# A change to a kernel

A Trainium2 kernel in raw Bass. Each change is traced through the code before it is run; then its result is given, and at the end why.

## The inputs

From the reference program:

~~~python
D_MODEL = 1024
BATCH = 1
SEQ = 256
DEPTH = 2
N_MIXERS = 2
HEAD_DIM = 64
N_HEADS = D_MODEL // HEAD_DIM
MIX_WIDTH = N_HEADS * HEAD_DIM
N_KV_A = max(1, N_HEADS // 8)
N_KV_B = max(1, N_HEADS // 4)
WINDOW = 128
MOBA_BLOCK = 256
MOBA_TOPK = 3
MOBA_Q_CHUNK = 16
ROPE_THETA = 10000.0
NORM_EPS = 1e-5
NEG = -1e30
N_LAYERS_A = (DEPTH + 1) // 2
N_LAYERS_B = DEPTH // 2
IN_A = 2 * MIX_WIDTH + 2 * N_KV_A * HEAD_DIM
IN_B = 2 * MIX_WIDTH + 2 * N_KV_B * HEAD_DIM
N_ATTN_HEADS = 8
N_KV_HEADS = 2
GQA_GROUP = N_ATTN_HEADS // N_KV_HEADS
ATTN_WIDTH = N_ATTN_HEADS * HEAD_DIM
KV_WIDTH = N_KV_HEADS * HEAD_DIM
ROPE_DIM = HEAD_DIM // 4
ROPE_THETA_2 = 500000.0
DILATED_PATTERNS = ((128, 1), (512, 4), (2048, 16))
ATTN_BLOCK = 128
SSM_HEAD_DIM = 64
SSM_HEADS = 16
SSM_INNER = SSM_HEADS * SSM_HEAD_DIM
SSM_GROUPS = 2
D_STATE = 128
CONV_WIDTH = 4
CHUNK = 128
CONV_CH = SSM_INNER + 2 * SSM_GROUPS * D_STATE
MIX_WIDTH_2 = ATTN_WIDTH + SSM_INNER
Q_END = ATTN_WIDTH
def setup_inputs(seed=0):
    out = dict(first_inputs(seed))
    for name, value in second_inputs(seed + 1).items():
        if name != "x":
            out[name + "_2"] = value
    return out
def setup_inputs(seed=0):
    import zlib
    import numpy as np
    out = dict(_drawn_inputs(seed))
    spreads = {}
    factors = {'norm_g': 4.859,
     'conv_b_2': 4.152,
     'ssm_norm_2': 2.849,
     'norm_ffn_2': 3.151,
     'final_norm_2': 2.86}
    for name, (base, spread) in spreads.items():
        noise = np.random.default_rng([zlib.crc32(name.encode()), seed]).standard_normal(out[name].shape)
        drawn = base * np.exp(spread * noise) if base else spread * noise
        out[name] = __import__('jax').numpy.asarray(drawn.astype(out[name].dtype))
    for name, factor in factors.items():
        out[name] = (out[name] * factor).astype(out[name].dtype)
    return out
~~~

## The kernel

This version passes the check below. Parts that the changes do not touch are left out, as marked.

~~~python
import math
from contextlib import ExitStack
import numpy as np
import concourse.bass as bass
from concourse import mybir
F32 = mybir.dt.float32
F32R = mybir.dt.float32r
BF16 = mybir.dt.bfloat16
I32 = mybir.dt.int32
ALU = mybir.AluOpType
ACT = mybir.ActivationFunctionType
AXX = mybir.AxisListType.X
S, D, P = 256, 1024, 128
M = S // P
KD = D // P
HD = 64
NEG = -1e30
BIG = 3e38
EPS = 1e-5
SCALE = HD ** -0.5
FF = 2816
KF = FF // P
# ... lines 23 to 29 left out
RAW, SPLIT = 3, 3
ANGLES_AT = (("rest", 10), ("chunk", 11), ("rest", 11), ("chunk", 12))
SINE_AT, TABLES_AT, ALOG_AT = 13, 21, 18
POOL_SPLITS = 6
POOL_BOTH = (2, 3)
AHEAD = 2
FIRST_ROWS_AT = 4
# ... lines 37 to 42 stand in the diff
QC = 3 * P
C_ID, C_U, C_CT = 0, P, 2 * P
C_COS, C_SIN, C_INV = C_CT + QC, C_CT + QC + 2 * HD, C_CT + QC + 4 * HD
C_KEEP = C_INV + 8
# ... lines 47 to 50 left out
def constants():
# ... lines 52 to 57 left out
    mult = [(d >= 0) * ((d <= 128).astype(np.float32) + (d % 4 == 0) + (d % 16 == 0)) for d in delta]
    for i, x in enumerate(mult):
# ... lines 60 to 72 left out
    for n, per in enumerate(seen):
        for i, x in enumerate(per):
# ... lines 75 to 77 left out
    for part in range(3):
        c[32 * part:32 * part + 32, C_SEL:] = np.eye(32)
    return c
class Step:
    def __init__(self, kind, i, *, loads=None, outs=None, needs=None, first=None, last=None, size=None,
                 buf=None, before=None, src=None, dst=None, k0=None, m=None, n=None, u=None, g=None, j=None,
                 t=None, q=None, bank=None, banks=None, obank=None, block=None, gain=None, added=None,
                 of=None, what=None, rstd=None, att=None, head=None, pair=None, half=None, p=None, pv=None,
                 oev=None, den=None, es=None, z=None, nkv=None, dt=None, kind_of=None, ev=None, rope=None,
# ... lines 87 to 92 stand in the diff
        self.bank, self.banks, self.obank, self.block = bank, banks, obank, block
        self.m, self.n, self.u, self.g, self.j, self.t, self.q, self.mg = m, n, u, g, j, t, q, mg
        self.gain, self.added, self.of, self.what, self.rstd = gain, added, of, what, rstd
        self.att, self.head, self.pair, self.half, self.p, self.pv = att, head, pair, half, p, pv
# ... lines 97 to 100 left out
class Bank:
    def __init__(self, at, before):
        self.at, self.before, self.freed = at, before, None
class Schedule:
    def __init__(self):
        self.steps, self.count, self.blocks, self.banks = [], {}, [], []
        self.parts, self.quarters, self.gains = 0, [], []
        self.soon, self.filled, self.added, self.turned, self.oturned = [], {}, {}, {}, {}
# ... lines 109 to 111 left out
    def step(self, kind, **of):
        s = Step(kind, self.count.get(kind, 0), **of)
        self.count[kind] = s.i + 1
        s.low_later = self.low_later
        self.steps.append(s)
        return s
    def bank(self):
        n = len(self.banks)
        b = Bank(n % NSCR, self.banks[n - NSCR] if n >= NSCR else None)
        assert b.before is None or b.before.freed is not None, "a bank is taken before it is freed"
        self.banks.append(b)
        return b
# ... lines 124 to 134 left out
    def chunk(self, loads, outs, needs, first, last, beside=()):
        order = [(b, wd, ts, m) for b, wd, ts in outs for m in range(M)]
        s = self.step("chunk", loads=loads, outs=order, needs=needs, first=first, last=last,
                      size=sum(x[0] for x in loads))
        self.goes_on(beside)
        assert self.step("rest", of=s).i == s.i
        if last:
            for b, _, _, m in order[:-1]:
                self.parts += 1
                b["ready"][m] = ("part", self.parts)
            order[-1][0]["ready"][M - 1] = ("chunk_tensor", s.i + 1)
        return s
    def two_chunks(self, pair, by_rows, beside, between):
        made = []
        for last, (loads, outs, needs) in enumerate(pair):
            order = [(b, wd, ts, m) for b, wd, ts in outs for m in range(M)]
            if by_rows:
                order = [order[0], order[2], order[1], order[3]]
            made.append(self.step("chunk", loads=loads, outs=order, needs=needs, first=False, last=bool(last),
                                  size=sum(x[0] for x in loads)))
        a, b = made
        a.due, b.due = [(a.i + AHEAD, 0)], [(a.i + AHEAD, 1)]
        for f in beside:
            f()
        self.step("rest", of=a).due = [(b.i + AHEAD, 0)]
        for f in between:
            f()
        self.step("rest", of=b).due = [(b.i + AHEAD, 1)]
        for o, _, _, m in b.outs[:-1]:
            self.parts += 1
# ... lines 165 to 170 stand in the diff
        self.quarters.append(None)
        return s
    def turn(self, src, dst, k0, m):
        b = self.bank()
        s = self.step("turn", src=src, dst=dst, k0=k0, m=m, bank=b)
        b.freed = (s, "vector")
# ... lines 177 to 180 left out
    def gain(self, src):
        if src is not None:
            self.loaded += 1
        g = {"src": src, "i": len(self.gains), "loaded": self.loaded, "users": [], "made": None}
        self.gains.append(g)
        return g
def attention(sc, n):
    a = sc.att
    quads = a["heads"] // 4
    if n:
        next(s for s in reversed(sc.steps) if s.kind in ("chunk", "rest")).low_waits = True
    by_vector, by_scalar = (BY_VECTOR, FLIP_BY_SCALAR) if quads == 4 else (BY_VECTOR_H, FLIP_BY_SCALAR_H)
    if 2 <= n <= quads + 1:
# ... lines 194 to 196 left out
        b.freed = (o, PARTS[o.kind][0])
# ... lines 198 to 209 left out
        sc.last_pv4 = a["pv"][-1]
# ... lines 211 to 221 left out
def add(sc, block, n, m):
    block["evac"][m] = sc.added[n, m] = sc.step("added", n=n, m=m, block=block)
# ... lines 224 to 227 left out
    sc.filled[n, m] = s
def turn_x(sc, n, *ms):
    for m in ms or range(M):
        sc.turned[n, m] = sc.turn(sc.filled[n, m], "x", 4 * n, m)
# ... lines 232 to 234 left out
    b.freed = (s, "vector")
    return s
def first_split(sc, of):
    sc.turned[of.n, of.m] = sc.step("first_split", of=of, n=of.n, m=of.m)
# ... lines 239 to 243 left out
    sc.rstd = sc.step("newton", what=what, before=a)
# ... lines 245 to 260 left out
        sc.rstd = sc.step("newton", what="both", before=a)
# ... lines 262 to 267 left out
def project_chunk(sc, w, cols, ks, block, first, last, beside=(), then=()):
# ... lines 269 to 274 left out
def halves(sc, w, cols, a=(), b=(), c=()):
# ... lines 276 to 279 left out
def out_product(sc, w, kt, beside, mid=False):
    sc.low_later = False
# ... lines 282 to 318 left out
        bk.freed = (s, "scalar")
# ... lines 320 to 324 left out
        bk.freed = (s, "scalar")
# ... lines 326 to 336 left out
        b.freed = (s, "vector")
# ... lines 338 to 340 left out
        sc.oturned[half, s.m] = sc.step("split_o", att=a, half=half, m=s.m, of=s)
# ... lines 342 to 346 left out
        sc.prob_readers, sc.last_pv4 = [None] * 4, None
    return a
def mixer_ab(sc, which, w_in, w_out, nkv, mid=False):
# ... lines 350 to 367 left out
        bk.freed = (s, "scalar")
# ... lines 369 to 371 left out
    sc.low_later = True
# ... lines 373 to 381 left out
        sc.gain_now = sc.gain(None)
# ... lines 383 to 391 left out
def hybrid(sc, layer, w, last_gain):
# ... lines 393 to 401 left out
        bk.freed = (s, "vector")
# ... lines 403 to 407 left out
    def back(j):
        b1, b2 = sc.bank(), sc.bank()
        s = sc.step("xback", j=j, banks=(b1, b2), conv=scan["silu", j + 1], sums=scan["sums"])
        b1.freed = b2.freed = (s, "scalar")
        scan["xback", j] = s
    def bback():
        b1, b2 = sc.bank(), sc.bank()
        s = sc.step("bback", banks=(b1, b2), conv=scan["silu", 0])
        b1.freed = b2.freed = (s, "scalar")
# ... lines 417 to 420 left out
        bk.freed = (scan["sums"], "vector")
# ... lines 422 to 424 left out
        bk.freed = (s, "scalar")
# ... lines 426 to 435 left out
        yb.freed = (y, "vector")
# ... lines 437 to 459 left out
        before = scan.get(f"soft{n - 1}")
        scan[f"soft{n}"] = sc.step(f"soft{n}", layer=layer, ev=ev, before=before)
    sc.low_later = True
# ... lines 463 to 486 left out
        sc.gain_now = sc.gain(("norm_ffn", layer))
# ... lines 488 to 496 left out
        for half in range(2):
# ... lines 498 to 507 left out
    sc.gain_now = sc.gain(last_gain)
    b0, b1 = sc.block(512), sc.block(512)
# ... lines 510 to 513 left out
    for j in range(KF // 2 - 2):
        if j == 1:
            hturn += [sc.turn(x, "h", 2 * x.u, 0) for x in pend]
        sc.chunk(*down(j), j == 0, False)
    ends = [down(KF // 2 - 2), down(KF // 2 - 1)]
    if layer == 0:
        def first_block_ends():
            for m in range(M):
                add(sc, b0, 0, m)
                times_gain(sc, 0, m)
        sc.two_chunks(ends, False, [first_block_ends], [lambda: turn_x(sc, 0, 0)])
        add(sc, b1, 1, 0)
        turn_x(sc, 0, 1)
        times_gain(sc, 1, 0)
        add(sc, b1, 1, 1)
        times_gain(sc, 1, 1)
        norm_goes_on(sc, False)
    else:
        def summed(n, m):
            add(sc, (b0, b1)[n], n, m)
            sc.step("square", n=n, m=m, added=sc.added[n, m])
        def scaled(n, m):
            return sc.step("scaled", n=n, m=m, gain=sc.gain_now)
        def first_rows_end():
            summed(0, 0)
            summed(1, 0)
            scaled(0, 0)
# ... lines 541 to 555 stand in the diff
    sc = Schedule()
    bk = sc.bank()
    s = sc.step("columns", bank=bk)
    bk.freed = (s, "vector")
# ... lines 560 to 576 left out
    sc.gain_now = sc.gain(("norm_g", 1))
# ... lines 578 to 580 left out
    hybrid(sc, 1, w["h"][1], ("final", 0))
    return sc
def due(s):
    if s.kind == "second_weights":
        return [(1, s.i)]
    if s.due is not None:
        return s.due
    if s.i < 2:
        return {("chunk", 0): [], ("rest", 0): [(2, 0)],
                ("chunk", 1): [(2, 1), (3, 0)], ("rest", 1): [(3, 1)]}[s.kind, s.i]
    return [(s.i + AHEAD, 0 if s.kind == "chunk" else 1)]
def half_of(c, half):
    return slice(half * c.size // 2, (half + 1) * c.size // 2)
PARTS = {
    "chunk": ("tensor", "scalar", "vector", "gpsimd"), "columns": ("tensor", "vector"), "first_turn": ("tensor", "vector"), "first_split": ("scalar", "vector"), "gained": ("vector",), "turn": ("tensor", "scalar", "vector"),
    "taps": ("tensor", "scalar"), "mid_gain": ("vector",), "square": ("scalar",), "row_square": ("scalar",), "meansq": ("vector", "gpsimd"), "newton": ("vector",), "added": ("vector",),
# ... lines 597 to 600 left out
    "flip4": ("tensor", "vector"), "scalar_flip4": ("tensor", "scalar"), "pv4": ("tensor",),
    "oev4": ("scalar",), "vector_oev4": ("vector",),  "sink": ("vector", "scalar"), "den": ("vector",), "gate": ("gpsimd",),
    "turn_gate": ("tensor", "vector"), "split_o": ("scalar", "vector"), "pool_rope": ("gpsimd",),
    "soft1": ("vector", "scalar"), "soft2": ("vector", "scalar"), "soft3": ("vector",),
# ... lines 605 to 611 stand in the diff
    def w3(ap):
        return ap.rearrange("(k p) n -> p k n", p=P)
    w = {"in_a": w3(t["w_in_a"][0]), "in_b": w3(t["w_in_b"][0]), "out0": w3(t["w_out"][0]), "out1": w3(t["w_out"][1]),
         "h": [{"in": w3(t["w_in_2"][i]), "out": w3(t["w_out_2"][i]), "gate": w3(t["w_gate_2"][i]),
                "up": w3(t["w_up_2"][i]), "down": w3(t["w_down_2"][i])} for i in range(2)]}
    sc = build_schedule(w)
    chunks = [s for s in sc.steps if s.kind == "chunk"]
# ... lines 619 to 621 left out
    def at(name, shape, dt, where=None):
        size = math.prod(shape[1:]) * (2 if dt == BF16 else 4)
        size = -(-size // 32) * 32
        if where is None:
# ... lines 626 to 629 left out
        return nc.alloc_sbuf_tensor_at(name, shape, dt, offset=where), where + size
    def keep(name, shape, dt=F32):
        return at(name, shape, dt)[0]
    at.end = 0
    h = keep("h", [P, M, D])
    xT = [keep("xT_hi", [P, KD, S], F32R), keep("xT_lo", [P, KD, S], F32R)]
    oT = [keep("oT_hi", [P, 12, S], F32R), keep("oT_lo", [P, 12, S], F32R)]
    warm, _ = at("warm", [P, 512], BF16, place[0] - 2 * 12 * S * 4)
    gain_rows8, _ = at("gain_rows8", [KD, P], F32, place[0] - 2 * 12 * S * 4 + 1024)
    gain_cols, _ = at("gain_cols", [P, KD], F32, place[0] - 2 * 12 * S * 4 + 1536)
    first_x = [at(f"first_x{i}", [P, 512], F32, place[0] - 2 * 12 * S * 4 + 2048 * (i + 1))[0] for i in range(4)]
    raw = [keep(f"raw{i}", [P, CH]) for i in range(RAW)]
    hi = [keep(f"hi{i}", [P, CH], F32R) for i in range(SPLIT)]
    lo = [keep(f"lo{i}", [P, CH], F32R) for i in range(SPLIT)]
    quarter = [keep(f"quarter{i}", [P, 512]) for i in range(2)]
    gains = keep("gains", [P, D])
    cst = keep("cst", [P, C_KEEP])
    masks = keep("masks", [P, 2 * QC + P + 32], BF16)
    csum = keep("csum", [P, P], BF16)
# ... lines 649 to 655 stand in the diff
    power = keep("power", [P, 2])
    posi = keep("posi", [P, M], I32)
    posf = keep("posf", [P, M])
    trig = keep("trig", [P, M, 2, 16])
    sinks = keep("sinks", [P, 2, 16])
    small = keep("small", [P, 2, 3, 16])
    taps = keep("taps", [P, 10 * NCT])
    convw = taps[:, 0:8 * NCT].rearrange("p (l t c) -> p l t c", l=2, t=4)
    convb = taps[:, 8 * NCT:10 * NCT].rearrange("p (l c) -> p l c", l=2)
    shift = keep("shift", [P, 16, M])
    esink = keep("esink", [P, 16, M])
    dens = keep("dens", [P, 8, M])
    totals = keep("totals", [P, 16, M])
# ... lines 669 to 671 left out
    hT = []
    end = base
    for i in range(2):
        x, end = at(f"hT{i}", [P, KF, S], F32R, end)
        hT.append(x)
    sil = []
    for i in range(2):
        x, end = at(f"silu_gate{i}", [P, M, UPW], F32, end)
        sil.append(x)
    scaled, _ = at("scaled", [P, M, D], F32, end)
    result, _ = at("result", [P, M, D], F32, base)
# ... lines 683 to 685 left out
        def put(name, shape, dt=F32, where=None):
# ... lines 687 to 741 left out
    turns, _ = at("trig_stage3", [P, M, 2, 8], F32, e)
    mid_rows = [at(f"mid_row{i}", [P, D], F32, A["q_at"] + 4 * D * i)[0] for i in range(2)]
    assert max(place[0], at.end) <= 229344, (place[0], at.end)
    psum = [nc.alloc_psum_tensor(f"bank{i}", [P, 512], F32) for i in range(8)]
    sem = {}
    for kind, who in PARTS.items():
        for e in who:
            sem[kind, e] = nc.alloc_semaphore(f"{kind}_{e}")
    raw_in = [nc.alloc_semaphore(f"raw_in{i}") for i in range(RAW)]
    part_done = nc.alloc_semaphore("part_done")
# ... lines 752 to 767 left out
    out_done = [nc.alloc_semaphore(f"out_done{m}") for m in range(M)]
    chain = {e: nc.alloc_semaphore(f"chain_{e}") for e in ("vector", "scalar", "gpsimd")}
    links = {"vector": 0, "scalar": 0, "gpsimd": 0}
    def ended(eng, step, who):
        eng.wait_ge(sem[step.kind, who], step.i + 1)
    def freed(eng, bank):
        if bank.before is not None:
            step, who = bank.before.freed
            ended(eng, step, who)
        return psum[4 + bank.at]
    def ready(eng, block, m):
        name, v = block["ready"][m]
        eng.wait_ge(part_done if name == "part" else sem["chunk", "tensor"], v)
# ... lines 781 to 785 left out
    def split_done(eng, i, half):
        if (i, half) in sc.pool_splits:
            eng.wait_ge(sem["chunk", "gpsimd"], sc.pool_splits.index((i, half)) + 1)
        else:
            eng.wait_ge(sem["chunk", "vector"], 2 * i + half + 1 - sum(x < (i, half) for x in sc.pool_splits))
    def split_low(engine, c, half):
        r, cols = c.i % SPLIT, half_of(c, half)
# ... lines 793 to 812 left out
    def _(sp):
        with nc.allow_non_contiguous_dma("small rows and weights by columns"):
            x = t["x"][0].rearrange("(m p) d -> p m d", p=P)
            def first_rows(m):
                sp.dma_start(h[:, m, 0:512], x[:, m, 0:512]).then_inc(x_first[m], 16)
            first_rows(0)
            sp.dma_start(cst[:, 0:P], t["cst"][:, 0:P]).then_inc(const_in, 16)
            def load(c):
# ... lines 821 to 824 left out
                off = 0
# ... lines 826 to 840 left out
                for n, (size, (wt, c0, cw, ks)) in enumerate(c.loads):
# ... lines 842 to 844 left out
                    else:
                        full = c.size // len(ks)
                        dst = slot[:, 0:c.size].rearrange("p (k n) -> p k n", n=full)[:, :, off:off + cw]
                        off += cw
                    sp.dma_start(dst, src).then_inc(raw_in[c.i % RAW], 16)
            def load_small():
                sp.dma_start(posi[:, :], t["positions_2"][0].rearrange("(m p) -> p m", p=P)).then_inc(small_in, 16)
                for n, name in enumerate(("dt_bias_2", "a_log_2", "d_skip_2")):
                    sp.dma_start(small[:, :, n, :], t[name].partition_broadcast(P)).then_inc(small_in, 16)
                sp.dma_start(taps_in[0:8 * NCT, :], t["conv_w_2"].rearrange("l t (c p) -> (l t c) p", p=P))\
                   .then_inc(small_in, 16)
                sp.dma_start(taps_in[8 * NCT:10 * NCT, :], t["conv_b_2"].rearrange("l (c p) -> (l c) p", p=P))\
                   .then_inc(small_in, 16)
            load(chunks[0])
            sp.dma_start(h[:, :, 512:D], x[:, :, 512:D]).then_inc(x_in, 16)
            load(chunks[1])
            load(chunks[2])
            for s in sc.steps:
                if s.kind == "chunk" and s.i + RAW < len(chunks):
                    load(chunks[s.i + RAW])
                if s.kind == "chunk" and s.i == SMALL_AT:
                    load_small()
            for n in range(2):
                sp.wait_ge(sem["result", "scalar"], n + 1)
# ... lines 869 to 875 stand in the diff
        def transpose(out, in_):
            return nc.tensor.transpose(out, in_, ident)
        def warmed(n):
            for _ in range(n):
                nc.tensor.matmul(psum[3][:, :], warm[:, 0:P], warm[:, :], start=True, stop=True)
        pe.wait_ge(warm_up, 1)
        warmed(6)
        for s in sc.steps:
            if s.kind == "columns":
                pe.wait_ge(const_in, 16)
                pe.wait_ge(columns_in, 16)
                nc.tensor.transpose(freed(pe, s.bank)[:, 0:KD], gain_rows8[:, :], cst[0:KD, C_ID:C_ID + KD])\
                  .then_inc(sem["columns", "tensor"], 1)
            if s.kind == "first_turn":
                pe.wait_ge(x_in if s.n else x_first[s.m], 16)
                bank = freed(pe, s.bank)
# ... lines 892 to 899 left out
            if s.kind in ("chunk", "rest"):
                c, half = (s, 0) if s.kind == "chunk" else (s.of, 1)
                for x in c.needs[half]:
                    ended(pe, x, "vector")
                if half == 0 and c.i:
                    split_done(pe, c.i, 0)
                src = {"x": xT, "o": oT, "h": hT}
# ... lines 907 to 912 stand in the diff
                    bank = psum[2 * b["pair"] + m]
                    for i, (name, k, off) in enumerate(ts):
                        if half == 0 and n == 0:
                            if c.i == 0 and i % 2 == 0:
# ... lines 917 to 919 left out
                            elif 2 * i == len(ts):
                                split_done(pe, c.i, 1)
                        still = [x[:, k, m * P:(m + 1) * P] for x in src[name]]
                        for j, (a, mv) in enumerate(((0, hi), (0, lo), (1, hi))):
# ... lines 924 to 930 stand in the diff
                    last.then_inc(sem["chunk", "tensor"], 1)
            elif s.kind == "turn":
                ended(pe, s.src, PARTS[s.src.kind][-1])
                bank = freed(pe, s.bank)
# ... lines 935 to 939 left out
            elif s.kind == "taps":
                pe.wait_ge(small_in, 16 * NSMALL)
                n = 10 * NCT
                nc.tensor.transpose(freed(pe, s.bank)[:, 0:n], taps_in[0:n, :], cst[0:n, C_ID:C_ID + n])\
                  .then_inc(sem["taps", "tensor"], 1)
            elif s.kind == "turn_k":
                B = A if s.rope.kind_of != "h" else Hb
                ended(pe, s.rope, "vector")
                bank = freed(pe, s.bank)
# ... lines 949 to 953 left out
            elif s.kind == "turn_q":
                B = A if s.rope.kind_of != "h" else Hb
                ended(pe, s.rope, PARTS[s.rope.kind][-1])
                bank = freed(pe, s.bank)
# ... lines 958 to 1069 left out
            elif s.kind == "off":
# ... lines 1071 to 1073 left out
                nc.tensor.matmul(bank[:, :], Hb["cross"][:, s.g, :], Hb["xgd"][:, s.g * 512:(s.g + 1) * 512],
                                 start=True, stop=True).then_inc(sem["off", "tensor"], 1)
    @blk.scalar
    def _(act):
        def split(c, half):
# ... lines 1079 to 1082 left out
            if half == 0 and c.i >= SPLIT:
                act.wait_ge(sem["chunk", "tensor"], c.i - SPLIT + 1)
            cols = half_of(c, half)
            nc.scalar.activation(hi[c.i % SPLIT][:, cols], raw[c.i % RAW][:, cols], ACT.Copy)\
              .then_inc(sem["chunk", "scalar"], 1)
        def done(ins, s):
            ins.then_inc(sem[s.kind, "scalar"], 1)
        def piece(k):
            cw = chunks[0].size // 4
            cols = slice(k * cw, (k + 1) * cw)
            act.wait_ge(raw_first[k] if k < 3 else raw_in[0], 16)
            nc.scalar.activation(hi[0][:, cols], raw[0][:, cols], ACT.Copy)\
              .then_inc(sem["chunk", "scalar"] if k % 2 else first_hi, 1)
        def load_masks():
            act.dma_start(sinks[:, 0, :], t["sinks_a"][0].partition_broadcast(P)).then_inc(sinks_in, 16)
            act.dma_start(stage[:, :], t["cst"][:, C_KEEP:C_ALL]).then_inc(masks_in, 16)
        act.dma_start(gain_rows8[:, :], t["norm_g"][0].rearrange("(k p) -> k p", p=P)).then_inc(columns_in, 16)
        junked = []
# ... lines 1101 to 1107 stand in the diff
                if s.kind == "rest" and s.i == 0:
                    act.dma_start(cst[:, P:C_KEEP], t["cst"][:, P:C_KEEP]).then_inc(const_in, 16)
                if s.kind == "rest" and s.i == 1:
                    load_masks()
# ... lines 1112 to 1117 left out
            elif s.kind == "turn":
                act.wait_ge(sem["turn", "tensor"], s.i + 1)
                bank = psum[4 + s.bank.at]
                if s.dst == "h":
                    out = hT[0][:, s.k0:s.k0 + 2, :].rearrange("p k t -> p (k t)")
# ... lines 1123 to 1129 left out
            elif s.kind == "first_split":
                ended(act, s.of, "vector")
                done(nc.scalar.activation(xT[0][:, 4 * s.n:4 * s.n + 4, s.m * P:(s.m + 1) * P],
                                          first_x[s.of.i][:, :].rearrange("p (k t) -> p k t", k=4), ACT.Copy), s)
            elif s.kind == "square":
                if s.added is not None:
# ... lines 1136 to 1141 stand in the diff
                done(nc.scalar.activation(Hb["xs"][:, s.m, :], h[:, s.m, :], ACT.Square,
                                          accum_out=sumsq[:, s.m:s.m + 1]), s)
            elif s.kind == "ev_kv":
                ended(act, s.rstd, "vector")
                bank = ready(act, s.block, s.m)
                B = Hb if s.dt is not None else A
                rs = rms[:, 1, s.m:s.m + 1]
# ... lines 1149 to 1151 left out
                if s.dt is not None:
# ... lines 1153 to 1156 left out
            elif s.kind == "ev_q":
                ended(act, s.rstd, "vector")
                bank = ready(act, s.block, s.m)
                B = Hb if s.kind_of == "h" else A
                done(nc.scalar.activation(B["q"][:, s.m, s.j * 512:(s.j + 1) * 512], bank[:, :], ACT.Copy,
                                          scale=rms[:, 1, s.m:s.m + 1]), s)
            elif s.kind == "ev_z":
                bank = ready(act, s.block, s.m)
                B = Hb if s.kind_of == "h" else A
                done(nc.scalar.activation(B["z"][:, s.m, s.j * 512:(s.j + 1) * 512], bank[:, :], ACT.Silu,
                                          scale=rms[:, 1, s.m:s.m + 1]), s)
            elif s.kind == "ev_x":
                bank = ready(act, s.block, s.m)
                if s.conv is not None:
                    ended(act, s.conv, "tensor")
                done(nc.scalar.activation(Hb["xin"][:, s.m, :], bank[:, :], ACT.Copy,
                                          scale=rms[:, 1, s.m:s.m + 1]), s)
            elif s.kind == "ev_up":
# ... lines 1175 to 1177 left out
                for m in range(M):
                    bank = ready(act, s.block, m)
                    last = nc.scalar.activation(sil[s.i % 2][:, m, :], bank[:, 0:UPW], ACT.Silu,
                                                scale=rms[:, 1, m:m + 1])
                done(last, s)
            elif s.kind == "result":
# ... lines 1184 to 1196 stand in the diff
                done(nc.scalar.activation(taps[:, :], psum[4 + s.bank.at][:, 0:10 * NCT], ACT.Copy), s)
            elif s.kind == "turn_k":
                B = A if s.rope.kind_of != "h" else Hb
                act.wait_ge(sem["turn_k", "tensor"], s.i + 1)
                done(nc.scalar.activation(B["kT"][:, 2 * s.t:2 * s.t + 2, :],
                                          psum[4 + s.bank.at][:, :].rearrange("p (g t) -> p g t", g=2), ACT.Copy), s)
            elif s.kind == "turn_q":
# ... lines 1204 to 1206 left out
                done(nc.scalar.activation(B["qT"][:, c0:c0 + 2, :],
                                          psum[4 + s.bank.at][:, :].rearrange("p (g t) -> p g t", g=2), ACT.Copy), s)
            elif s.kind == "scores":
# ... lines 1210 to 1212 left out
                if s.before is not None:
                    ended(act, s.before, "tensor")
                bank, pr = psum[4 + s.bank.at], B["prob"][:, hd % 4 * QC:hd % 4 * QC + QC]
                nc.scalar.activation(pr[:, 0:P], bank[:, 0:P], ACT.Exp, scale=-1.0, bias=shift[:, hd, 0:1],
                                     accum_out=totals[:, hd, 0:1])
                done(nc.scalar.activation(pr[:, P:QC], bank[:, P:QC], ACT.Exp, scale=-1.0,
                                          bias=shift[:, hd, 1:2], accum_out=totals[:, hd, 1:2]), s)
# ... lines 1220 to 1234 left out
            elif s.kind == "split_o":
                B = Hb if s.att["kind"] == "h" else A
                ended(act, s.of, "vector")
                ks, ms = slice(4 * s.half, 4 * s.half + 4), slice(s.m * P, (s.m + 1) * P)
# ... lines 1239 to 1293 left out
            elif s.kind == "join":
                act.wait_ge(sem["join", "vector"], s.i + 1)
                square_sum(Hb["xs"][:, s.m, s.g * 512:(s.g + 1) * 512], rmy[:, 0, 2 * s.g + s.m:2 * s.g + s.m + 1], s)
    @blk.gpsimd
    def _(pool):
# ... lines 1299 to 1308 left out
        after = {id(sc.gains[g["i"] - 1]["users"][-1]): g for g in sc.gains[1:] if g["src"] is not None}
        for s in sc.steps:
# ... lines 1311 to 1314 left out
            if s.kind in ("chunk", "rest"):
                for i, half in due(s):
                    if (i, half) in sc.pool_splits:
                        pool.wait_ge(sem["chunk", "scalar"], 2 * i + half + 1)
                        split_low(nc.gpsimd, chunks[i], half).then_inc(sem["chunk", "gpsimd"], 1)
# ... lines 1320 to 1323 left out
            if s.kind == "meansq":
                pool.wait_ge(sem["meansq", "vector"], s.i + 1)
                _, ms, rs, _ = norm_parts(s)
                nc.gpsimd.tensor_tensor(rs, ms, power[:, 0:1] if s.what == "out" else power[:, :], ALU.pow).then_inc(sem["meansq", "gpsimd"], 1)
# ... lines 1328 to 1361 left out
            hs, cols = slice(8 * s.j, 8 * s.j + 8), slice(s.j * 512, (s.j + 1) * 512)
# ... lines 1363 to 1374 left out
    def _(dve):
        tt, ts, stt = nc.vector.tensor_tensor, nc.vector.tensor_scalar, nc.vector.scalar_tensor_tensor
        def chained(ins):
            link(dve, "vector", ins)
        def split(c, half):
            dve.wait_ge(sem["chunk", "scalar"], 2 * c.i + half + 1)
            split_low(nc.vector, c, half).then_inc(sem["chunk", "vector"], 1)
        def done(ins, s):
            ins.then_inc(sem[s.kind, "vector"], 1)
        def piece(k):
            cw = chunks[0].size // 4
            cols = slice(k * cw, (k + 1) * cw)
            dve.wait_ge(sem["chunk", "scalar"] if k % 2 else first_hi, k // 2 + 1)
            tt(lo[0][:, cols], raw[0][:, cols], hi[0][:, cols].bitcast(F32), ALU.subtract)\
                .then_inc(sem["chunk", "vector"] if k % 2 else first_lo, 1)
# ... lines 1390 to 1395 left out
        def rotate(B, x, m, n, kind):
            if kind == "h":
                cos = spread(trig[:, m, 0, :].unsqueeze(1), [P, n, 16])
                sin = spread(trig[:, m, 1, :].unsqueeze(1), [P, n, 16])
                x, wd, half = x[:, :, 0:16], 16, 8
            else:
                cos = spread(cst[:, C_COS + m * HD:C_COS + (m + 1) * HD].unsqueeze(1), [P, n, HD])
                sin = spread(cst[:, C_SIN + m * HD:C_SIN + (m + 1) * HD].unsqueeze(1), [P, n, HD])
                wd, half = HD, HD // 2
# ... lines 1405 to 1416 left out
        def angles(part):
# ... lines 1418 to 1436 left out
            else:
                chained(ts(angle[:, :, 0, :], angle[:, :, 0, :], math.pi / 2, None, ALU.add))
                lim = float(np.nextafter(np.float32(math.pi), np.float32(0)))
                ts(angle[:, :, :, :], angle[:, :, :, :], lim, -lim, ALU.min, ALU.max).then_inc(setup_dve, 1)
# ... lines 1441 to 1449 left out
        for s in sc.steps:
# ... lines 1451 to 1483 left out
            elif s.kind == "first_turn":
# ... lines 1485 to 1487 left out
                done(tt(first_x[s.i][:, :].rearrange("p (k t) -> p k t", k=4),
                        psum[4 + s.bank.at][:, :].rearrange("p (k t) -> p k t", k=4),
# ... lines 1490 to 1492 left out
            elif s.kind == "first_split":
                ended(dve, s, "scalar")
                a, b = (x[:, 4 * s.n:4 * s.n + 4, s.m * P:(s.m + 1) * P] for x in xT)
                done(tt(b, first_x[s.of.i][:, :].rearrange("p (k t) -> p k t", k=4), a.bitcast(F32), ALU.subtract), s)
            elif s.kind == "turn":
                dve.wait_ge(sem["turn", "scalar"], s.i + 1)
                bank = psum[4 + s.bank.at]
                if s.dst == "h":
                    a, b = (x[:, s.k0:s.k0 + 2, :].rearrange("p k t -> p (k t)") for x in hT)
                    done(tt(b, bank[:, :], a.bitcast(F32), ALU.subtract), s)
                else:
                    a, b = (x[:, s.k0:s.k0 + 4, s.m * P:(s.m + 1) * P] for x in (xT if s.dst == "x" else oT))
                    done(tt(b, bank[:, :].rearrange("p (k t) -> p k t", k=4), a.bitcast(F32), ALU.subtract), s)
            elif s.kind == "meansq":
                sq, ms, _, _ = norm_parts(s)
                if s.what == "y":
                    dve.wait_ge(sem["join", "scalar"], s.of)
                    done(ts(ms, sq, 1.0 / 512, EPS, ALU.mult, ALU.add), s)
                elif s.what == "both":
                    ended(dve, s.before, "scalar")
# ... lines 1513 to 1522 stand in the diff
                    chained(tt(ms, q[:, :, 0], q[:, :, 1], ALU.add))
# ... lines 1524 to 1530 stand in the diff
                if s.what == "out":
                    chained(stt(y, rs, ms, rs, ALU.mult, ALU.mult))
                else:
                    chained(tt(y, rs, rs, ALU.mult))
                    chained(tt(y, y, ms, ALU.mult))
                chained(ts(y, y, -0.5, 1.5, ALU.mult, ALU.add))
                last = tt(rs, rs, y, ALU.mult)
                if s.what == "both":
                    chained(last)
                    last = tt(rs, rs, rms[:, 2, :], ALU.mult)
                done(last, s)
            elif s.kind == "added":
                bank = ready(dve, s.block, s.m)
                x = h[:, s.m, s.n * 512:(s.n + 1) * 512]
                done(tt(x, bank[:, :], x, ALU.add), s)
            elif s.kind == "ev_up":
                dve.wait_ge(sem["ev_up", "scalar"], s.i + 1)
                if s.before is not None:
                    ended(dve, s.before, "tensor")
                for m in range(M):
                    last = stt(quarter[s.buf][:, m * UPW:(m + 1) * UPW], psum[2 * s.block["pair"] + m][:, UPW:2 * UPW],
                               rms[:, 1, m:m + 1], sil[s.i % 2][:, m, :], ALU.mult, ALU.mult)
# ... lines 1553 to 1574 left out
            elif s.kind == "scores":
# ... lines 1576 to 1578 left out
                added = {"a": masks[:, 0:QC], "b": masks[:, QC:2 * QC], "h": log_mult}[a["kind"]]
# ... lines 1580 to 1615 left out
            elif s.kind == "split_o":
                B = Hb if s.att["kind"] == "h" else A
                ended(dve, s, "scalar")
                ks, ms = slice(4 * s.half, 4 * s.half + 4), slice(s.m * P, (s.m + 1) * P)
# ... lines 1620 to 1682 left out
            elif s.kind == "join":
# ... lines 1684 to 1687 left out
                chained(tt(y, psum[4 + s.bank.at][:, :], y, ALU.add))
                if s.obank is not None:
                    t_ = Hb["rot1"][:, :]
                    chained(tt(t_.rearrange("p (s d) -> p s d", d=HD),
                               psum[4 + s.obank.at][:, :].rearrange("p (s d) -> p s d", d=HD),
                               spread(Hb["ecs"][:, 8 * s.g:8 * s.g + 8].unsqueeze(2), [P, 8, HD]), ALU.mult))
                    chained(tt(y, y, t_, ALU.add))
                ended(dve, s.z, "scalar")
                done(tt(y, y, Hb["z"][:, s.m, c], ALU.mult), s)
            elif s.kind == "ynorm":
                ended(dve, s.rstd, "vector")
                dve.wait_ge(gain_in, 16 * s.gain["loaded"])
                if s.before is not None:
                    ended(dve, s.before, "tensor")
                c = slice(s.g * 512, (s.g + 1) * 512)
                n = 2 * s.g + s.m
                done(stt(quarter[s.buf][:, :], Hb["xs"][:, s.m, c], rmy[:, 2, n:n + 1], gains[:, c],
                         ALU.mult, ALU.mult), s)
            elif s.kind == "final":
                ended(dve, s.rstd, "vector")
                done(stt(h[:, s.m, :], h[:, s.m, :], rms[:, 2, s.m:s.m + 1], mid_rows[0][:, :], ALU.mult, ALU.mult), s)
            elif s.kind == "scaled":
                dve.wait_ge(gain_in, 16 * s.gain["loaded"])
                ended(dve, sc.added[s.n, s.m], "vector")
                c = slice(s.n * 512, (s.n + 1) * 512)
                done(tt(scaled[:, s.m, c], h[:, s.m, c], gains[:, c], ALU.mult), s)
            elif s.kind == "result":
# ... lines 1715 to 1721 stand in the diff
        "w_up_2", "w_down_2", "final_norm_2", "final_g"]
def kernel(**inputs):
    from concourse import bacc
# ... lines 1725 to 1727 left out
    for name in _INS:
        a = np.ascontiguousarray(inputs[name])
        arrays[f"in_{name}"] = a
        t[name] = nc.dram_tensor(f"in_{name}", a.shape, mybir.dt.from_np(a.dtype), kind="ExternalInput").ap()
    c = constants()
    arrays["in_cst"] = c
    t["cst"] = nc.dram_tensor("in_cst", c.shape, F32, kind="ExternalInput").ap()
    t["out"] = nc.dram_tensor("out", (1, S, D), F32, kind="ExternalOutput").ap()
# ... lines 1736 to 1738 left out
~~~

## The check

Each version is built for the chip and then run in the instruction-level simulator with its race detector on. The run must end, and the outputs must be finite and agree with the reference within bounds. A version can fail by a data race, a semaphore race, a deadlock, NaN or inf, wrong values, a read of memory that it has not written, or a refusal by the build. The simulator fills memory that was never written with NaN and refuses most reads of bytes that still belong to an earlier tile.

## Change 1, to the kernel above

~~~diff
--- before.py
+++ after.py
@@ -37,6 +37,8 @@
 SMALL_AT = 6
 CH = 8 * 272
 NSCR = 4
+TAIL = slice(512, 768), slice(768, D)
+ROW_BY_SCALAR = 384
 BY_VECTOR = (2,)
 FLIP_BY_SCALAR = (1, 2, 3, 4)
 BY_VECTOR_H, FLIP_BY_SCALAR_H = (2,), (1, 2)
@@ -87,6 +89,7 @@
                  layer=None, conv=None, soft=None, sums=None, xback=None, bback=None,
                  decay=None, mg=None):
         self.kind, self.i, self.due, self.low_later, self.low_waits = kind, i, None, False, False
+        self.tails, self.closes = (), False
         self.loads, self.outs, self.needs, self.size = loads, outs, needs, size
         self.first, self.last = first, last
         self.buf, self.before, self.src, self.dst, self.k0 = buf, before, src, dst, k0
@@ -165,6 +168,12 @@
             o["ready"][m] = ("part", self.parts)
         o, _, _, m = b.outs[-1]
         o["ready"][m] = ("chunk_tensor", b.i + 1)
+        if by_rows:
+            a.closes, b.tails = True, (self.bank(), self.bank())
+            o["ready"][m] = ("chunk_tensor", a.i + 1)
+            self.parts += 1
+            self.tail_part = self.parts
+        return a, b
     def quarter(self, kind, **of):
         n = len(self.quarters)
         s = self.step(kind, buf=n % 2, before=self.quarters[n - 2] if n >= 2 else None, **of)
@@ -541,15 +550,21 @@
             scaled(1, 0)
             ms.append(sc.step("meansq", what="out", m=0, of=sc.count["square"]))
         ms = []
-        sc.two_chunks(ends, True, [first_rows_end], ())
+        _, ending = sc.two_chunks(ends, True, [first_rows_end], ())
         rs = sc.step("newton", what="out", m=0, before=ms[0])
         sc.step("result", m=0, rstd=rs)
+        add(sc, b1, 1, 1)
         summed(0, 1)
+        part = sc.step("part_sum", of=sc.count["square"])
+        tails = []
+        for q in range(2):
+            tails.append(sc.step("tail_added", q=q, bank=ending.tails[q], of=ending))
+            sc.step("square", n=1, m=1, q=q, added=tails[q])
+        sc.added[1, 1] = tails[1]
+        part = sc.step("part_sum", of=sc.count["square"] - 1, before=part)
         first = scaled(0, 1)
-        part = sc.step("part_sum", of=sc.count["square"])
-        summed(1, 1)
+        ms.append(sc.step("meansq", what="out", m=1, of=sc.count["square"], before=part))
         second = scaled(1, 1)
-        ms.append(sc.step("meansq", what="out", m=1, of=sc.count["square"], before=part))
         rs = sc.step("newton", what="out", m=1, before=ms[1])
         sc.step("result", m=1, rstd=rs, before=first, added=second)
 def build_schedule(w):
@@ -605,7 +620,7 @@
     "sums": ("tensor", "vector", "scalar"), "conv": ("tensor", "scalar", "vector"), "conv_silu": ("scalar",),
     "bback": ("tensor", "scalar"), "xback": ("tensor", "scalar", "gpsimd"),
     "decay": ("tensor", "scalar", "vector"), "diag": ("tensor",), "off": ("tensor",),
-    "join": ("vector", "scalar"), "ynorm": ("vector",), "final": ("vector",), "scaled": ("vector",), "part_sum": ("vector",),
+    "join": ("vector", "scalar"), "ynorm": ("vector",), "final": ("vector",), "scaled": ("vector",), "part_sum": ("vector",), "tail_added": ("vector",),
     "result": ("vector", "scalar"),
 }
 def build(nc, t):
@@ -649,7 +664,7 @@
     identb = keep("identb", [P, P], BF16)
     ones = keep("ones", [P, P])
     junk = keep("junk", [P, 512], BF16)
-    sumsq = keep("sumsq", [P, 4])
+    sumsq = keep("sumsq", [P, 5])
     rms = keep("rms", [P, 3, M])
     rmy = keep("rmy", [P, 3, 4])
     newt = keep("newt", [P, 3, 2])
@@ -869,7 +884,7 @@
                 c = slice(n * 512, (n + 1) * 512)
                 sp.dma_start(t["out"][0, 0:P, c], result[:, 0, c]).then_inc(out_done[0], 16)
             sp.wait_ge(sem["result", "vector"], 1)
-            sp.dma_start(t["out"][0, P:S, 512:D], result[:, 1, 512:D]).then_inc(out_done[0], 16)
+            sp.dma_start(t["out"][0, P:S, ROW_BY_SCALAR:D], result[:, 1, ROW_BY_SCALAR:D]).then_inc(out_done[0], 16)
             sp.wait_ge(out_done[0], 48)
     @blk.tensor
     def _(pe):
@@ -907,6 +922,18 @@
                 r = c.i % SPLIT
                 per = len(c.outs) // 2
                 for n, (b, wd, ts, m) in enumerate(c.outs[half * per:(half + 1) * per]):
+                    if c.tails and half == 1 and n == per - 1:
+                        for q, tail in enumerate(c.tails):
+                            bank = freed(pe, tail)
+                            for i, (_, k, off) in enumerate(ts):
+                                still = [x[:, k, m * P:(m + 1) * P] for x in hT]
+                                cols = slice(off + q * wd // 2, off + (q + 1) * wd // 2)
+                                for j, (a, mv) in enumerate(((0, hi), (0, lo), (1, hi))):
+                                    last = nc.tensor.matmul(bank[:, 0:wd // 2], still[a], mv[r][:, cols],
+                                                            start=i == 0 and j == 0, stop=i == len(ts) - 1 and j == 2)
+                            if q == 0:
+                                last.then_inc(part_done, 1)
+                        break
                     if c.first and b["before"]:
                         e = b["before"]["evac"][m]
                         ended(pe, e, "vector" if e.kind in ("added", "ev_up") else "scalar")
@@ -924,7 +951,7 @@
                             last = nc.tensor.matmul(
                                 bank[:, 0:wd], still[a], mv[r][:, off:off + wd],
                                 start=c.first and i == 0 and j == 0,
-                                stop=c.last and i == len(ts) - 1 and j == 2)
+                                stop=(c.last or c.closes and half == 1 and n == per - 1) and i == len(ts) - 1 and j == 2)
                     if c.last and (half == 0 or n < per - 1):
                         last.then_inc(part_done, 1)
                 if half:
@@ -1101,7 +1128,7 @@
         def square_sum(x, out, s):
             if junked:
                 ended(act, junked[-1], "scalar")
-            done(nc.scalar.activation(junk[:, :], x, ACT.Square, accum_out=out), s)
+            done(nc.scalar.activation(junk[:, 0:x.shape[-1]], x, ACT.Square, accum_out=out), s)
             junked.append(s)
         for s in sc.steps:
             if s.kind in ("second_weights", "chunk", "rest"):
@@ -1136,6 +1163,9 @@
                     ended(act, s.added, "vector")
                 else:
                     act.wait_ge(x_in if s.n else x_first[s.m], 16)
+                if s.q is not None:
+                    square_sum(h[:, 1, TAIL[s.q]], sumsq[:, 3 + s.q:4 + s.q], s)
+                    continue
                 square_sum(h[:, s.m, s.n * 512:(s.n + 1) * 512], sumsq[:, 2 * s.m + s.n:2 * s.m + s.n + 1], s)
             elif s.kind == "row_square":
                 ended(act, s.added, "vector")
@@ -1184,13 +1214,12 @@
                 ended(act, s.rstd, "vector")
                 if s.before is not None:
                     ended(act, s.before, "vector")
-                for n in range(2 - s.m):
-                    c = slice(n * 512, (n + 1) * 512)
+                for c in (slice(0, ROW_BY_SCALAR),) if s.m else (slice(0, 512), slice(512, D)):
                     done(nc.scalar.activation(result[:, s.m, c], scaled[:, s.m, c], ACT.Copy,
                                               scale=rms[:, 1, s.m:s.m + 1]), s)
                 if s.m:
                     act.wait_ge(sem["result", "scalar"], 3)
-                    act.dma_start(t["out"][0, P:S, 0:512], result[:, 1, 0:512]).then_inc(out_done[1], 16)
+                    act.dma_start(t["out"][0, P:S, 0:ROW_BY_SCALAR], result[:, 1, 0:ROW_BY_SCALAR]).then_inc(out_done[1], 16)
                     act.wait_ge(out_done[1], 16)
             elif s.kind == "taps":
                 act.wait_ge(sem["taps", "tensor"], 1)
@@ -1513,10 +1542,10 @@
                     done(ts(ms, sumsq[:, 0:M], 1.0 / D, EPS, ALU.mult, ALU.add), s)
                 else:
                     dve.wait_ge(sem["square", "scalar"], s.of)
-                    q = sumsq[:, :].rearrange("p (m n) -> p m n", n=2)
+                    q = sumsq[:, 0:4].rearrange("p (m n) -> p m n", n=2)
                     if s.before is not None:
                         ended(dve, s.before, "vector")
-                        done(stt(ms, q[:, 1, 1:2], 1.0 / D, newt[:, 1, 0:1], ALU.mult, ALU.add), s)
+                        done(stt(ms, sumsq[:, 4:5], 1.0 / D, newt[:, 1, 0:1], ALU.mult, ALU.add), s)
                         continue
                     if s.what == "out":
                         q = q[:, s.m:s.m + 1, :]
@@ -1524,7 +1553,20 @@
                     done(ts(ms, ms, 1.0 / D, EPS, ALU.mult, ALU.add), s)
             elif s.kind == "part_sum":
                 dve.wait_ge(sem["square", "scalar"], s.of)
-                done(ts(newt[:, 1, 0:1], sumsq[:, 2:3], 1.0 / D, EPS, ALU.mult, ALU.add), s)
+                if s.before is None:
+                    done(ts(newt[:, 1, 0:1], sumsq[:, 2:3], 1.0 / D, EPS, ALU.mult, ALU.add), s)
+                else:
+                    ended(dve, s.before, "vector")
+                    done(stt(newt[:, 1, 0:1], sumsq[:, 3:4], 1.0 / D, newt[:, 1, 0:1], ALU.mult, ALU.add), s)
+            elif s.kind == "tail_added":
+                if s.q == 0:
+                    dve.wait_ge(part_done, sc.tail_part)
+                else:
+                    dve.wait_ge(sem["chunk", "tensor"], s.of.i + 1)
+                if s.q == 0:
+                    ended(dve, sc.added[1, 1], "vector")
+                x = h[:, 1, TAIL[s.q]]
+                done(tt(x, psum[4 + s.bank.at][:, 0:256], x, ALU.add), s)
             elif s.kind == "newton":
                 ended(dve, s.before, "gpsimd")
                 _, ms, rs, y = norm_parts(s)
@@ -1715,7 +1757,7 @@
                 if s.m:
                     ended(dve, s.added, "vector")
                     ended(dve, s.rstd, "vector")
-                    done(ts(result[:, 1, 512:D], scaled[:, 1, 512:D], rms[:, 1, 1:2], None, ALU.mult), s)
+                    done(ts(result[:, 1, ROW_BY_SCALAR:D], scaled[:, 1, ROW_BY_SCALAR:D], rms[:, 1, 1:2], None, ALU.mult), s)
     program.close()
 _INS = ["x", "norm_g", "w_in_a", "sinks_a", "w_in_b", "w_out", "positions_2", "norm_mix_2", "w_in_2", "conv_w_2",
         "conv_b_2", "dt_bias_2", "a_log_2", "d_skip_2", "ssm_norm_2", "w_out_2", "norm_ffn_2", "w_gate_2",
~~~

### Trace

1. Hunks in order.
   - Constants `TAIL` (512:768, 768:1024) and `ROW_BY_SCALAR = 384`.
   - `Step` gains `tails` and `closes`.
   - `two_chunks`, for `by_rows` only: takes two scratch banks, moves the last output's ready value to `a.i + 1`, counts one more part, and returns `a, b`.
   - `hybrid`, layer 1 end: `add(sc, b1, 1, 1)` early, two `tail_added` steps, two tail squares, a second `part_sum`, and `sc.added[1, 1] = tails[1]`.
   - `PARTS`: a `tail_added` semaphore on vector.
   - `sumsq` goes from 4 to 5 columns.
   - The output DMA split of row block 1 moves from 512 to 384.
   - Tensor: tail matmuls, and an extra `stop`.
   - Scalar: a narrower `junk`, squares into `sumsq[:, 3 + s.q]`, and result columns 0:384.
   - Vector: `meansq`, `part_sum`, `tail_added` and the result columns.

2. Output order. `by_rows` gives (b0,m0), (b1,m0), (b0,m1), (b1,m1), and `per` is 2. Steps run chunk a, chunk b, `first_rows_end`, rest a, rest b. Does closing (b1,m1) after rest a signal correctly? In rest a, n = 1 satisfies `c.closes and half == 1 and n == per - 1`, so `stop` falls on that last matmul. The increment of `sem["chunk", "tensor"]` at the end of the rest makes a.i + 1, which is the value now in `ready`. Matmuls complete in program order per the Trainium skill (TensorE: Matmul & The Clock Gate), so that value covers the group. Rest b no longer writes that bank.

3. Part counts. Chunk b contributes (b0,m0), (b1,m0) and (b0,m1), which is three, matching `b.outs[:-1]`. The tail's q = 0 adds the fourth, matching `self.tail_part`. After `break`, `if half:` leads to the chunk increment on the q = 1 tail's last matmul, giving b.i + 1. Both tail signals agree with their waits.

4. Tail operands. `off + q * wd // 2` with wd = 512 gives off..off+256 and off+256..off+512. `bank[:, 0:256]` is 1 KiB of a 2 KiB bank, and each q has its own bank. `start` is set on the first matmul and `stop` on the last. The weight slots `hi` and `lo` were waited for during chunk b's half 0, where `split_done(pe, c.i, 1)` is printed. Could the scratch banks still be in use? `freed(pe, tail)` waits for the bank's earlier reader, and `self.bank()` asserts that this reader is set. No later bank is taken, so leaving `tail.freed` unset harms nothing.

5. Memory. Five floats are 20 bytes, padded to 32, and four floats were also padded to 32, so no placement moves. `sumsq[:, 3:4]` and `sumsq[:, 4:5]` are written by the tail squares before `part_sum` and `meansq` wait on the square counts. The old (1,1) square no longer exists, so nothing else writes column 3 in this phase.

6. Square counts. Let N be the count after square (0,1). The first `part_sum` waits for N. After both tail squares the count is N+2. The second `part_sum` waits for `count - 1` = N+1, and the `meansq` for N+2. Those values fit, provided the squares run.

7. Vector order after rest b: newton m0, result m0 (scalar part and possibly others), `added` (1,1), `added` (0,1), `part_sum`, `tail_added` q=0, `tail_added` q=1, `part_sum`, `scaled` (0,1), `meansq`, and so on.

8. Does `tail_added` q = 0 wait for the early `added` (1,1)? The emitter says `if s.q == 0:` then `ended(dve, sc.added[1, 1], "vector")`. This runs while vector instructions are emitted, inside `build`, after `sc = build_schedule(w)` has returned. The dictionary is therefore read in its final state. `add(sc, b1, 1, 1)` stored the `added` step there, but `hybrid` later executes `sc.added[1, 1] = tails[1]`. The layer 1 `hybrid` is the last call before `return sc`, and the printed lines after the assignment (`part_sum`, `scaled`, `meansq`, `newton`, `result`) do not store into `sc.added`. The entry is thus the q = 1 step.

9. Numbers for that wait. `tail_added` steps exist only here, so their indices are 0 and 1. `ended` becomes `eng.wait_ge(sem[step.kind, who], step.i + 1)`, which is `sem["tail_added", "vector"] >= 2`. The semaphore is incremented by `done(tt(x, psum...), s)` of q = 0, making 1, and of q = 1, making 2. Both stand after this wait on the same vector queue. At the wait the value is 0. The queue cannot pass an instruction whose wait is unmet, since the Trainium skill (PSUM — Partial Sum Buffer) calls VectorE's queue strict FIFO.

10. Can another engine supply the count? `PARTS` lists `"tail_added": ("vector",)` only, and no other printed line increments that semaphore. Scalar then stops at the first tail square, whose `ended(act, s.added, "vector")` needs `tail_added` >= 1. `result` for m = 1 never arrives, and sync's wait for `sem["result", "vector"]` to reach 1 never ends.

11. Remaining places. `scaled` (1,1) reads the same entry and would want count 2, which suits it, since it follows both tails. The result split is consistent: scalar writes and sends 0:384, and vector writes 384:1024, which sync sends. `junk[:, 0:256]` keeps its chain through `junked`. `tail_added` takes one PSUM tensor input and one SBUF input on vector, which is legal. None of these faults earlier.

12. Forecast: the build has no evident refusal, the earlier layers run unchanged, and the vector engine then blocks on every schedule at `tail_added` q = 0. That step waits for its own and its successor's increments. A hang is expected, with no earlier race found in the printed lines.

Verdict before the run: it deadlocks (chance of passing: 3 in 100).

### Result

The version deadlocked.

~~~text
DeadlockException: Deadlock detected!
simulate(): machine quiescent with 8 timeline(s) still parked — deadlock:
  Core 0: DVE waits for an instruction of its own.
  Core 0: DVE is stuck at I-9446 (TensorTensor, kernel.py:1569): tail_added_vector (Sem182) is 0 and must be >= 2. DVE I-9446 (TensorTensor, kernel.py:1569) would add 1, but DVE is stuck at it; 1 more instruction would add to it.
  Core 0: ACT is stuck at I-7424 (EventSemaphore, just before kernel.py:1131): tail_added_vector (Sem182) is 0 and must be >= 1. DVE I-9446 (TensorTensor, kernel.py:1569) would add 1, but DVE is stuck at it; 1 more instruction would add to it.
  Core 0: PE is stuck at I-9478 (EventSemaphore, just after kernel.py:932): barrier_Pool_Activation_PE_DVE_SP_release (Sem97) is 0 and must be >= 1. PL I-9485 (EventSemaphore) would add 4, but comes 4 instructions after I-7635, where PL is stuck.
  Core 0: SP is stuck at I-612 (DMACopy, kernel.py:887): result_vector (Sem183) is 0 and must be >= 1. DVE I-9469 (TensorScalarPtr, kernel.py:1760) would add 1, but comes 14 instructions after I-9446, where DVE is stuck.
  Core 0: PL is stuck at I-7635 (TensorTensor, kernel.py:1356): meansq_vector (Sem119) is 12 and must be >= 13. DVE I-9457 (TensorScalarPtr, kernel.py:1548) would add 1, but comes 7 instructions after I-9446, where DVE is stuck.
~~~

## Trying a fix

Step 8 of the trace found it, and step 9 gives the numbers: DVE's `tail_added_vector` is 0 and must be >= 2, since `sc.added[1, 1] = tails[1]` precedes emission. The repair records the early `added` step on each tail while the schedule still holds it.

~~~diff
--- before.py
+++ after.py
@@ -559,5 +559,5 @@
         tails = []
         for q in range(2):
-            tails.append(sc.step("tail_added", q=q, bank=ending.tails[q], of=ending))
+            tails.append(sc.step("tail_added", q=q, bank=ending.tails[q], of=ending, before=sc.added[1, 1]))
             sc.step("square", n=1, m=1, q=q, added=tails[q])
         sc.added[1, 1] = tails[1]
@@ -1565,5 +1565,5 @@
                     dve.wait_ge(sem["chunk", "tensor"], s.of.i + 1)
                 if s.q == 0:
-                    ended(dve, sc.added[1, 1], "vector")
+                    ended(dve, s.before, "vector")
                 x = h[:, 1, TAIL[s.q]]
                 done(tt(x, psum[4 + s.bank.at][:, 0:256], x, ALU.add), s)
~~~

The q = 0 wait now names an `added` step earlier on the vector queue, so its count is reachable; `scaled` (1, 1) still wants both tails. PE had already passed its tail matmuls and stood at the closing barrier. No space or semaphore total changes. The risk is a second fault behind the deadlock, in the tail squares, the `newt` sums or the split result, whose printed waits and columns agree. Chance of passing: 88 in 100.

The patched version passed the check.

The run confirms that the early addition gives `tail_added` q = 0 a count it can reach, and that the doubts the forecast held about tail squares, `newt` sums and the split result bring no failure in the simulator; the patched version was not run on a chip. The patch cures the fault and gives up no overlap or part of the change. No other printed lookup of `sc.added` needs mending: `scaled` (1, 1) rightly wants the last tail.

## Why change 1 failed

A wait placed ahead of its own increments in one queue cannot be met; the code's order of increments and the message decide it. Before the change the last entry in `sc.added[1, 1]` came from `summed(1, 1)`, and the lookup while instructions are emitted, in `scaled` (1, 1), named that addition, which was already queued. A chip would hang too, since the skill page on PSUM calls VectorE's queue strict FIFO; that is not run.

The trace in hindsight. The forecast was right. Steps 8 and 9 decided it, and step 10's ACT and SP stalls are confirmed. One detail is false, and harmless: step 1 lists the return of `a, b` under `by_rows` only, while `return a, b` stands outside that `if`. Step 5 holds: `summed(1, 1)`, whose square wrote column 3, is gone, and at the end of layer 1 only the q = 0 tail square writes that column now. Step 6's counts N, N+1 and N+2 agree with the code. The patched version clears the doubts of steps 2 to 4 in the simulator. Step 4 rested on `split_done` lines whose surrounding conditions are partly left out.

To carry over. When a schedule table entry is overwritten while steps are built and is looked up again when instructions are emitted, resolve the lookup to its final value and check that the wait does not name the waiting instruction or a later one on the same engine.
